# A change to a kernel

A Trainium2 kernel in Tile for eight cores. Each change is traced through the code before it is run; then its result is given, and at the end why.

## The inputs

From the reference program:

~~~python
D_MODEL = 1024
BATCH = 1
SEQ = 512
DEPTH = 2
N_HEADS = 4
HEAD_DIM = D_MODEL // N_HEADS
BLOCK = 128
D_FF = 2816
N_EXPERTS = 8
TOP_K = 2
D_FF_EXPERT = D_FF // 4
PLE_DIM = 256
N_A = DEPTH // 2
N_B = DEPTH - N_A
N_DENSE = (DEPTH + 1) // 2
N_MOE = DEPTH // 2
DEEPNORM_ALPHA = (2.0 * DEPTH) ** 0.25
DEEPNORM_BETA = (8.0 * DEPTH) ** -0.25
FORGET_BIAS_INIT = 2.0
LN_EPS = 1e-5
kernel_name = "yoco_stickbreak_fox_moe_deepnorm"
_drawn_inputs = setup_float32
def setup_float32(seed: int = 0) -> dict:
    key = jax.random.key(0)
    ks = jax.random.split(key, 20)
    d = D_MODEL
    f32 = jnp.float32
    sd = d ** -0.5
    beta = DEEPNORM_BETA
    nrm = lambda k, shape: jax.random.normal(k, shape, f32)
    x = nrm(ks[0], (BATCH, SEQ, d))
    p = nrm(ks[1], (DEPTH, BATCH, SEQ, PLE_DIM))
    qkv_col_scale = jnp.concatenate([jnp.ones((2 * d,), f32), jnp.full((d,), beta, f32)])
    a_w_qkv = nrm(ks[2], (N_A, d, 3 * d)) * sd * qkv_col_scale
    a_w_o = nrm(ks[3], (N_A, d, d)) * sd * beta
    kvf_col_scale = jnp.concatenate([jnp.ones((d,), f32), jnp.full((d,), beta, f32),
                                     jnp.ones((N_HEADS,), f32)])
    kvf_w = nrm(ks[4], (d, 2 * d + N_HEADS)) * sd * kvf_col_scale
    kvf_b_f = FORGET_BIAS_INIT + 0.1 * nrm(ks[5], (N_HEADS,))
    b_w_q = nrm(ks[6], (N_B, d, d)) * sd
    b_w_o = nrm(ks[7], (N_B, d, d)) * sd * beta
    ffn_w_gu = nrm(ks[8], (N_DENSE, d, 2 * D_FF)) * sd
    ffn_w_down = nrm(ks[9], (N_DENSE, D_FF, d)) * (D_FF ** -0.5) * beta
    moe_w_router = nrm(ks[10], (N_MOE, d, N_EXPERTS)) * sd
    moe_w_gu = nrm(ks[11], (N_MOE, N_EXPERTS, d, 2 * D_FF_EXPERT)) * sd
    moe_w_down = nrm(ks[12], (N_MOE, N_EXPERTS, D_FF_EXPERT, d)) * (D_FF_EXPERT ** -0.5) * beta
    ple_w_proj = nrm(ks[13], (DEPTH, PLE_DIM, d)) * (PLE_DIM ** -0.5) * beta
    ple_w_gate = nrm(ks[14], (DEPTH, d, d)) * sd
    ln_g = 1.0 + 0.02 * nrm(ks[15], (DEPTH, 2, d))
    ln_b = 0.02 * nrm(ks[16], (DEPTH, 2, d))
    return {"x": x, "p": p, "a_w_qkv": a_w_qkv, "a_w_o": a_w_o,
            "kvf_w": kvf_w, "kvf_b_f": kvf_b_f, "b_w_q": b_w_q, "b_w_o": b_w_o,
            "ffn_w_gu": ffn_w_gu, "ffn_w_down": ffn_w_down,
            "moe_w_router": moe_w_router, "moe_w_gu": moe_w_gu, "moe_w_down": moe_w_down,
            "ple_w_proj": ple_w_proj, "ple_w_gate": ple_w_gate,
            "ln_g": ln_g, "ln_b": ln_b}
def setup_float32(seed=0):
    import zlib
    import numpy as np
    out = dict(_drawn_inputs(seed))
    spreads = {}
    factors = {'kvf_b_f': 64.0}
    for name, (base, spread) in spreads.items():
        noise = np.random.default_rng([zlib.crc32(name.encode()), seed]).standard_normal(out[name].shape)
        drawn = base * np.exp(spread * noise) if base else spread * noise
        out[name] = jnp.asarray(drawn.astype(out[name].dtype))
    for name, factor in factors.items():
        out[name] = (out[name] * factor).astype(out[name].dtype)
    return out
def setup_inputs():
    return {k: jnp.asarray(v).astype(jnp.bfloat16) for k, v in setup_float32(0).items()}
~~~

## The kernel

This version passes the check below. Lines that stand in the diff are not repeated here, as marked.

~~~python
import numpy as np
import ml_dtypes
import concourse.bass as bass
from concourse import mybir
BF = mybir.dt.bfloat16
F32 = mybir.dt.float32
ACT = mybir.ActivationFunctionType
ALU = mybir.AluOpType
AX = mybir.AxisListType
PSUM = bass.MemoryType.PSUM
G8 = [list(range(8))]
ALPHA = float((2.0 * 2) ** 0.25)
EPS = 1e-5
SCALE = 1.0 / 16.0
NEG = -1.0e30
ALL8 = ("core_a", "core_b", "hbm")
def input_shard_spec():
    return {
        "p": (None, None, ALL8, None),
        "ffn_w_down": (None, ALL8, None),
        "moe_w_gu": (None, ALL8, None, None),
# ... lines 22 to 28 stand in the diff
    c[:, 256:384] = 1.0
# ... lines 30 to 35 stand in the diff
    for core in range(8):
        p = core % 2
        q = np.arange(64)
        tok = 64 * (q // 32) + 32 * p + q % 32
        out[core, :, 0:64] = (np.arange(128)[:, None] < tok[None, :])
        q = np.arange(128)
        tok = 64 * (q // 32) + 32 * p + q % 32
        out[core, :, 64:320] = np.where(np.arange(256)[None, :] <= tok[:, None], 0.0, NEG)
    return out.reshape(8 * 128, -1).astype(ml_dtypes.bfloat16)
def kernel(tc, ins, outs):
    nc = tc.nc
    out = outs[0]
    x = ins["x"][0]
    V, S, P, T = nc.vector, nc.scalar, nc.gpsimd, nc.tensor
    c_static = nc.inline_tensor(_static_consts(), "c_static")
    c_core = nc.inline_tensor(_core_consts(), "c_core")
    pid_s = nc.sync.partition_id()
    pid_v = nc.vector.partition_id()
    h_s = pid_s // 2
    p_v = pid_v % 2
    ctx = []
    LNEXP = "natural_log_exp_and_others"
    def order(a, b, cls=mybir.DependencyClass.NoSync):
        tc.add_manual_dep(a.ins, b.ins.name, mybir.DependencyInfo(cls, mybir.DependencyReason.DATA), reason="order")
        return a
    def gate_on(dmas, b):
        for d in dmas:
            order(d, b, mybir.DependencyClass.Sync)
    def pool(name, bufs=1, **kw):
        cm = tc.tile_pool(name=name, bufs=bufs, **kw)
        ctx.append(cm)
        return cm.__enter__()
    const = pool("const")
    wts = pool("wts")
# ... lines 70 to 84 stand in the diff
    def load(name, shape, src, tag=None):
        t = wts.tile(shape, BF, name=name, tag=tag or name)
        nc.sync.dma_start(out=t[:], in_=src)
        return t
    wqkv = ins["a_w_qkv"][0].rearrange("(k q) n -> q k n", q=128)
# ... lines 90 to 95 stand in the diff
    maskB = cc_t[:, 64:320]
# ... lines 97 to 106 stand in the diff
        return nc.sync.dma_start(out=out_, in_=in_)
    def load8(t, src, n=2):
        v = src.rearrange("(k q) n -> q k n", q=128)
        w = 8 // n
        return [dma(t[:, i * w:(i + 1) * w], v[:, i * w:(i + 1) * w]) for i in range(n)]
    wo_a = wts.tile([128, 8, 1024], BF, name="wo_a", tag="wo")
    load8(wo_a, ins["a_w_o"][0])
    wgu = wts.tile([128, 2, 8, 352], BF, name="wgu")
    gsrc = ins["ffn_w_gu"][0].rearrange("(k q) n -> q k n", q=128)
    for j in range(2):
        dma(wgu[:, j], gsrc[:, :, bass.ds(pid_s * 352 + 2816 * j, 352)])
    wdn = wts.tile([128, 3, 1024], BF, name="wdn")
    dsrc = ins["ffn_w_down"][0]
    dma(wdn[:, 0:2], dsrc[0:256].rearrange("(k q) n -> q k n", q=128))
    dma(wdn[0:96, 2], dsrc[256:352])
    wproj = {}
    def load_proj(i):
# ... lines 124 to 167 stand in the diff
            for k in range(2):
                T.matmul(b[:, m * 64:(m + 1) * 64], lhsT=wproj[l][:, k, m * 128:(m + 1) * 128], rhs=pT[:, l, k, :],
                         start=(k == 0), stop=(k == 1))
        t = act.tile([128, 512], F32, name=f"proj{l}")
        V.tensor_copy(t[:], b[:])
        return t
    OFF = [0, 256, 448, 576, 640]
    def proj_T(wt, rhs_of_k, n, dst, nm):
        for m in range(2):
            b = bank(nm)
            for k in range(8):
                T.matmul(b[:, 0:n], lhsT=wt[:, k, m * 128:(m + 1) * 128], rhs=rhs_of_k(k), start=(k == 0), stop=(k == 7))
            (V.tensor_copy if m == 0 else S.copy)(dst[:, m, :], b[:, 0:n])
# ... lines 181 to 187 stand in the diff
    zb = [bank("z0"), bank("z1")]
    zslot = [zb[0][:, 0:256], zb[0][:, 256:448], zb[1][:, 0:128], zb[1][:, 128:192]]
    for kb in range(4):
        for m in range(2):
            T.matmul(zslot[kb], lhsT=kT[:, m, kb * 128:(kb + 1) * 128], rhs=qT[:, m, kb * 64:256], start=(m == 0), stop=(m == 1))
    S.preload_act_table(ACT.Softplus)
    for b, lo, hi in ((zb[0], 0, 448), (zb[1], 448, 640)):
        n = hi - lo
        last = S.activation(spf[:, lo:hi], b[:, 0:n], ACT.Softplus, scale=SCALE)
        V.scalar_tensor_tensor(ls[:, lo:hi], b[:, 0:n], SCALE, spf[:, lo:hi], op0=ALU.mult, op1=ALU.subtract)
        P.tensor_copy(spb[:, lo:hi], spf[:, lo:hi])
    order(S.preload_act_table_set(LNEXP), last)
    for kb in range(4):
        V.tensor_tensor(spb[:, OFF[kb]:OFF[kb] + 64], spf[:, OFF[kb]:OFF[kb] + 64], maskA, op=ALU.mult)
    v_sb = act.tile([128, 4, 256], BF, name="v_sb", tag="v_sb")
    for c in range(4):
        b = bank("vp")
        for k in range(8):
            T.matmul(b[:, 0:256], lhsT=xT[:, k, c * 128:(c + 1) * 128], rhs=wa[2][:, k, :], start=(k == 0), stop=(k == 7))
        (V.tensor_copy if c % 2 == 0 else S.copy)(v_sb[:, c, :], b[:, 0:256])
    tb = [bank("t0"), bank("t1")]
    tslot = [tb[0][:, 0:256], tb[0][:, 256:448], tb[1][:, 0:128], tb[1][:, 128:192]]
    for kb in range(4):
        T.matmul(tslot[kb], lhsT=tri_tail, rhs=spb[:, OFF[kb]:OFF[kb + 1]], start=True, stop=(kb == 3))
        for j in range(kb + 1, 4):
            n = 256 - 64 * j
            T.matmul(tslot[kb][:, (j - kb) * 64:(j - kb) * 64 + n], lhsT=ones, rhs=spb[:, OFF[j]:OFF[j + 1]],
                     start=False, stop=(j == 3))
    aT = act.tile([128, 640], BF, name="aT")
    for b, lo, hi in ((tb[0], 0, 448), (tb[1], 448, 640)):
        V.tensor_tensor(ls[:, lo:hi], ls[:, lo:hi], b[:, 0:hi - lo], op=ALU.subtract)
        S.activation(aT[:, lo:hi], ls[:, lo:hi], ACT.Exp)
    for kb in range(4):
        V.tensor_tensor(aT[:, OFF[kb]:OFF[kb] + 64], aT[:, OFF[kb]:OFF[kb] + 64], maskA, op=ALU.mult)
    def attn_out(lhs, rhs_of, dst, nm):
        osend = act.tile([128, 8, 64], BF, name=nm)
        for m in range(2):
            b = bank("o")
            for kb in range(4):
                T.matmul(b[:, kb * 64:256], lhsT=lhs[:, kb, m * 128:(m + 1) * 128], rhs=rhs_of(kb),
                         start=(kb == 0), stop=(kb == 3))
# ... lines 229 to 284 stand in the diff
            w = min(128, ff - c * 128)
            bg, bu = bank("g"), bank("u")
            for k in range(8):
                i = T.matmul(bg[0:w, :], lhsT=gslice(k, c * 128, w), rhs=rview(src, k), start=(k == 0), stop=(k == 7))
            for k in range(8):
                T.matmul(bu[0:w, :], lhsT=uslice(k, c * 128, w), rhs=rview(src, k), start=(k == 0), stop=(k == 7))
            if c == 0:
                first_mm[0] = i
# ... lines 293 to 300 stand in the diff
            for m4 in range(4):
                m = half * 4 + m4
                b = bank("y")
                for c in range(nch):
                    w = min(128, ff - c * 128)
                    T.matmul(b[:, :], lhsT=wd[0:w, c, m * 128:(m + 1) * 128], rhs=hT[0:w, c], start=(c == 0), stop=(c == nch - 1))
                (V.tensor_copy if m % 2 == 0 else S.copy)(ys[:, :, m4 * 64:(m4 + 1) * 64],
# ... lines 308 to 321 stand in the diff
    wbv = wts.tile([128, 8, 257], BF, name="wbv", tag="wqkv2")
    wbq = wts.tile([128, 8, 256], BF, name="wbq", tag="wqkv0")
    bf_bc = const.tile([128, 1], BF, name="bf_bc")
    wrt = const.tile([128, 8, 8], BF, name="wrt")
    wo_b = wts.tile([128, 8, 1024], BF, name="wo_b", tag="wo")
    with nc.allow_non_contiguous_dma(reason="forget column"):
        gate_on([dma(wbv[:, :, 0:256], kvs[:, :, bass.ds(h_s * 256 + 1024, 256)]),
                 dma(wbv[:, :, 256:257], kvs[:, :, bass.ds(h_s + 2048, 1)]),
                 dma(wb[:], kvs[:, :, bass.ds(h_s * 256, 256)]),
                 dma(wbq[:], ins["b_w_q"][0].rearrange("(k q) n -> q k n", q=128)[:, :, bass.ds(h_s * 256, 256)]),
                 dma(bf_bc[:], ins["kvf_b_f"][None, bass.ds(h_s, 1)].to_broadcast([128, 1])),
# ... lines 333 to 374 stand in the diff
            wpg_b = wts.tile([128, 8, 1024], BF, name="wpg_b", tag="wpg")
            wmdn = wts.tile([128, 6, 1024], BF, name="wmdn")
            msrc = ins["moe_w_down"][0, 0]
            gate_on([dma(wmdn[:, 0:5], msrc[0:640].rearrange("(k q) n -> q k n", q=128)),
                     dma(wmdn[0:64, 5], msrc[640:704]),
                     *load8(wpg_b, ins["ple_w_gate"][1])], i)
        (V.tensor_copy if c % 2 == 0 else S.copy)(v2[:, c, :], b[:, 0:256])
    bff = const.tile([128, 1], F32, name="bff")
    V.tensor_copy(bff[:], bf_bc[:])
    V.tensor_scalar(ft[:], ft[:], bff[:, 0:1], None, op0=ALU.add)
    fa = act.tile([128, 4], F32, name="fa")
    S.activation(fa[:], ft[:], ACT.Abs)
    S.activation(fa[:], fa[:], ACT.Exp, scale=-1.0)
    S.activation(fa[:], fa[:], ACT.Ln, bias=1.0)
    fm = act.tile([128, 4], F32, name="fm")
    V.tensor_scalar(fm[:], ft[:], -1.0, 0.0, op0=ALU.mult, op1=ALU.max)
    V.tensor_tensor(fm[:], fm[:], fa[:], op=ALU.add)
    V.tensor_scalar(fm[:], fm[:], 16.0, None, op0=ALU.mult)
    lhi = act.tile([128, 4], BF, name="lhi")
    lhf = act.tile([128, 4], F32, name="lhf")
    llo = act.tile([128, 4], BF, name="llo")
    V.tensor_copy(lhi[:], fm[:])
    V.tensor_copy(lhf[:], lhi[:])
    V.tensor_tensor(llo[:], fm[:], lhf[:], op=ALU.subtract)
    lbc = act.tile([128, 4, 2, 128], BF, name="lbc", tag="lbc")
# ... lines 400 to 408 stand in the diff
    PT = act.tile([128, 640], BF, name="PT")
    for j in range(2):
        n = 256 * (j + 1)
        b = bank("zB")
        for m in range(2):
            T.matmul(b[:, 0:n], lhsT=qT2[:, m, j * 128:(j + 1) * 128], rhs=kT2[:, m, 0:n], start=(m == 0), stop=False)
        for c in range(2 * (j + 1)):
            for hl in range(2):
                T.matmul(b[:, c * 128:n], lhsT=lbc[:, c, hl, :], rhs=U[:, 0:n - c * 128], start=False, stop=False)
        T.matmul(b[:, n - 256:n], lhsT=ident, rhs=maskB, start=False, stop=True)
        mx = tmp.tile([128, 1], F32, name="mx", tag="mx")
        V.tensor_reduce(mx[:], b[:, 0:n], axis=AX.X, op=ALU.max)
        V.tensor_scalar(mx[:], mx[:], -SCALE, None, op0=ALU.mult)
        pe = act.tile([128, 512], F32, name="pe", tag="psg")
        sm = tmp.tile([128, 1], F32, name="sm", tag="sm")
        S.activation(pe[:, 0:n], b[:, 0:n], ACT.Exp, scale=SCALE, bias=mx[:, 0:1], accum_out=sm[:])
        V.reciprocal(sm[:], sm[:])
        pb = tmp.tile([128, 512], BF, name="pb", tag="pb")
        V.tensor_scalar(pb[:, 0:n], pe[:, 0:n], sm[:, 0:1], None, op0=ALU.mult)
        tpb = bank("ptp", BF)
        for kb in range(2 * (j + 1)):
            T.transpose(tpb[:, kb * 128:(kb + 1) * 128], pb[:, kb * 128:(kb + 1) * 128], ident)
        for kb in range(2 * (j + 1)):
            q0 = max(64 * kb, 128 * j)
            w = 128 * (j + 1) - q0
# ... lines 434 to 450 stand in the diff
    sel = act.tile([64, 8], BF, name="sel")
    V.tensor_scalar(sel[:], lg[:], srt[:, 1:2], None, op0=ALU.is_ge)
    b = bank("pos")
    T.matmul(b[0:64, 0:8], lhsT=sc[0:64, 384:448], rhs=sel[:], start=True, stop=True)
    T.matmul(b[:, 8:16], lhsT=ones[0:64, :], rhs=sel[:], start=True, stop=True)
    posm = act.tile([64, 8], F32, name="posm")
    V.tensor_tensor(posm[:], b[0:64, 0:8], sel[:], op=ALU.mult)
    slot = act.tile([64, 4, 8, 16], BF, name="slot", tag="kT")
    def slots(c):
# ... lines 460 to 466 stand in the diff
            for k in range(2):
                T.matmul(b[:, k * 256:(k + 1) * 256], lhsT=x3tok[:, (k2 * 2 + k) * 128:(k2 * 2 + k + 1) * 128],
                         rhs=slot[:, 2 * h:2 * h + 2].rearrange("t c e s -> t e c s"), start=True, stop=True)
            (V.tensor_copy if k2 % 2 == 0 else S.copy)(
                xsend[h][:, :, k2 * 64:(k2 + 1) * 64].rearrange("q e (k s) -> q e k s", s=32),
                b[:, :].rearrange("q (k e s) -> q e k s", k=2, e=8))
        a2a(xd[h], xsend[h])
    slots(0)
    slots(1)
    dispatch(0)
    V.tensor_copy(xsend[1][:, :, 256:264], b[:, 8:16].unsqueeze(2).to_broadcast([128, 8, 8]))
# ... lines 478 to 483 stand in the diff
    S.activation(num[:], num[:], ACT.Exp)
    den = act.tile([64, 1], F32, name="den")
    V.tensor_scalar(den[:], num[:, 8:9], 1.0, None, op0=ALU.add)
    V.reciprocal(den[:], den[:])
    gt = act.tile([64, 8], BF, name="gt")
    V.tensor_scalar(gt[:], num[:, 0:8], den[:, 0:1], None, op0=ALU.mult)
    gslot = act.tile([64, 4, 128], BF, name="gslot", tag="qT")
    V.tensor_tensor(gslot[:].rearrange("t c (e s) -> t c e s", s=16), slot[:],
# ... lines 492 to 498 stand in the diff
    yret = [yA_r[i // 2][:].rearrange("q r f -> q (r f)")[:, (i % 2) * 1024:(i % 2) * 1024 + 1024] for i in range(4)]
    ysend = [tmp.tile([128, 2, 1024], BF, name=f"ysend{h}", tag="ys") for h in range(2)]
    def expert_h(h):
        for c in range(6):
            w = min(128, 704 - c * 128)
            bg, bu = bank("g"), bank("u")
            for bb, o in ((bg, 0), (bu, 704)):
                for k in range(8):
                    T.matmul(bb[0:w, 0:256], lhsT=wmgu[:, k, o + c * 128:o + c * 128 + w],
                             rhs=xd[h][:, :, k * 32:(k + 1) * 32].rearrange("q r (c s) -> q c r s", s=16),
                             start=(k == 0), stop=(k == 7))
            sg = tmp.tile([128, 256], BF, name="sg", tag="sg")
            last = S.activation(sg[0:w], bg[0:w, 0:256], ACT.Silu)
            V.tensor_tensor(hB[0:w, h, c], bu[0:w, 0:256], sg[0:w], op=ALU.mult)
        return last
    def expert_y(h, send):
        for c2 in range(2):
            for n in range(2):
                b = bank("y")
                for c in range(6):
                    w = min(128, 704 - c * 128)
                    T.matmul(b[:, :], lhsT=hB[0:w, h, c, c2 * 128:(c2 + 1) * 128], rhs=wmdn[0:w, c, n * 512:(n + 1) * 512],
                             start=(c == 0), stop=(c == 5))
                (V.tensor_copy if n == 0 else S.copy)(ysend[h][:, c2, n * 512:(n + 1) * 512], b[:, :])
            if send:
# ... lines 524 to 530 stand in the diff
    ET = mybir.EngineType
    fv = nc.values_load(flag[:], engines=(ET.PE, ET.Activation, ET.DVE), min_val=0, max_val=64)
    with tc.If(fv > 32):
        expert_h(1)
        expert_y(1, False)
    S.preload_act_table_set(LNEXP)
# ... lines 537 to 560 stand in the diff
~~~

## The check

Each version is built for the chip and then run in the instruction-level simulator with its race detector on. The run must end, and the outputs must be finite and agree with the reference within bounds. A version can fail by a data race, a semaphore race, a deadlock, NaN or inf, wrong values, a read of memory that it has not written, or a refusal by the build. The simulator fills memory that was never written with NaN and refuses most reads of bytes that still belong to an earlier tile. Tile gives a tile its slot at its first write; tiles of one tag take their slots in the order in which the code first writes them, while other ready work may be reordered; a deadlock over slots is found when the kernel is built.

## Change 1, to the kernel above

~~~diff
--- before.py
+++ after.py
@@ -22,7 +22,7 @@
         "moe_w_down": (None, ALL8, None, None),
     }
 def _static_consts():
-    c = np.zeros((128, 128 * 5 + 64), np.float32)
+    c = np.zeros((128, 128 * 6 + 64), np.float32)
     i = np.arange(128)
     c[:, 0:128] = np.eye(128)
     c[:, 128:256] = (i[:, None] > i[None, :])
@@ -30,6 +30,7 @@
     c[:, 384:512] = (i[:, None] <= i[None, :])
     c[:, 512:640] = 1.0
     c[:, 640:704] = np.arange(1, 65)[None, :]
+    c[:, 704:832] = 1.0 / 1024.0
     return c.astype(ml_dtypes.bfloat16)
 def _core_consts():
     out = np.zeros((8, 128, 64 + 256), np.float32)
@@ -70,15 +71,18 @@
     act = pool("act")
     tmp = pool("tmp", bufs=2)
     ex = pool("ex")
-    ps = pool("ps", bufs=8, space=PSUM)
+    ps = pool("ps", bufs=6, space=PSUM)
+    psz = pool("psz", bufs=2, space=PSUM)
     def bank(name="bank", dt=F32):
         n = 512 if dt == F32 else 1024
         return ps.tile([128, n], dt, name=name, tag="bank")
-    sc = const.tile([128, 704], BF, name="sc")
-    nc.sync.dma_start(out=sc[:], in_=c_static[:, :])
-    ident = sc[:, 0:128]
+    sc = const.tile([128, 832], BF, name="sc")
+    ident_t = const.tile([128, 128], BF, name="ident_t")
+    nc.sync.dma_start(out=ident_t[:], in_=c_static[:, 0:128])
+    ident = ident_t[:, :]
     tri_tail = sc[:, 128:256]
     ones = sc[:, 256:384]
+    ones_avg = sc[:, 704:832]
     x_sb = act.tile([128, 4, 1024], BF, name="x_sb", tag="big8")
     for c in range(4):
         nc.sync.dma_start(out=x_sb[:, c, :], in_=x[c * 128:(c + 1) * 128, :])
@@ -90,6 +94,7 @@
     wa = [wts.tile([128, 8, 256], BF, name=f"wa{j}", tag=f"wqkv{j}") for j in range(3)]
     for j in (1, 0, 2):
         nc.sync.dma_start(out=wa[j][:], in_=wqkv[:, :, bass.ds(h_s * 256 + 1024 * j, 256)])
+    nc.sync.dma_start(out=sc[:], in_=c_static[:, :])
     cc_t = const.tile([128, 320], BF, name="cc_t")
     nc.sync.dma_start(out=cc_t[:], in_=c_core[bass.ds(pid_s * 128, 128), :])
     maskA = cc_t[:, 0:64]
@@ -97,10 +102,6 @@
     lnp = const.tile([64, 128], BF, name="lnp")
     for j, nm in enumerate(("ln_g", "ln_b")):
         nc.sync.dma_start(out=lnp[j * 32:(j + 1) * 32, :], in_=ins[nm].rearrange("i j (k q) -> (i j k) q", q=128))
-    lng = const.tile([128, 2, 2, 2, 8], F32, name="lng")
-    b = bank("tp", BF)
-    T.transpose(b[:, 0:64], lnp[:], sc[0:64, 0:64])
-    V.tensor_copy(lng[:].rearrange("q a i j k -> q (a i j k)"), b[:, 0:64])
     p_sb = act.tile([64, 2, 256], BF, name="p_sb")
     nc.sync.dma_start(out=p_sb[:], in_=ins["p"][:, 0].rearrange("l t c -> t l c"))
     def dma(out_, in_):
@@ -124,44 +125,36 @@
         wproj[i] = wts.tile([128, 2, 1024], BF, name=f"wproj{i}", tag="wproj")
         return [dma(wproj[i][:], ins["ple_w_proj"][i].rearrange("(k q) n -> q k n", q=128))]
     load_proj(0)
-    onesf = const.tile([128, 128], F32, name="onesf")
-    V.memset(onesf[:], 1.0 / 1024.0)
     def exch(name, shape, dt=BF):
         return ex.tile(shape, dt, name=name)
     oA_r = exch("oA_r", [128, 8, 64])
-    x1_r = exch("x1_r", [128, 8, 520])
+    x1_r = [exch(f"x1_r{h}", [128, 8, 256 + 8 * h]) for h in range(2)]
     yA_r = [exch(f"yA_r{i}", [128, 8, 256]) for i in range(2)]
-    x2_r = exch("x2_r", [128, 8, 512])
+    x2_r = [exch(f"x2_r{h}", [128, 4, 512]) for h in range(2)]
     oB_r = exch("oB_r", [128, 8, 64])
-    allbufs = [oA_r, x1_r, *yA_r, x2_r, oB_r]
-    ccm = tc.collective(replica_groups=G8, shared_outs=[b[:] for b in allbufs], sems=15)
+    allbufs = [oA_r, *x1_r, *yA_r, *x2_r, oB_r]
+    ccm = tc.collective(replica_groups=G8, shared_outs=[b[:] for b in allbufs], sems=19)
     cc = ccm.__enter__()
     semi = iter(cc.sems)
     def a2a(dst, src, pat="R p S f -> S p R f"):
         sm = next(semi)
         inc = cc.remote_dma_broadcast_einops(dst[:], src[:], remote_sem=sm, rearrange=pat)
         cc.wait_inc(sm, inc, acquire=[dst[:]])
-    def allg(dst, src):
+    def allg(dst, src, pat="R p f -> S p R f"):
         sm = next(semi)
-        inc = cc.remote_dma_broadcast_einops(dst[:], src[:], remote_sem=sm, repeat="R p f -> S p R f")
+        inc = cc.remote_dma_broadcast_einops(dst[:], src[:], remote_sem=sm, repeat=pat)
         cc.wait_inc(sm, inc, acquire=[dst[:]])
     xT = act.tile([128, 8, 512], BF, name="xT", tag="xT")
-    for k in range(8):
+    for c in range(4):
         b = bank("tp", BF)
-        for c in range(4):
-            T.transpose(b[:, c * 128:(c + 1) * 128], x_sb[:, c, k * 128:(k + 1) * 128], ident)
-        (V.tensor_copy if k % 2 == 0 else S.copy)(xT[:, k, :], b[:, 0:512])
-    xqT = act.tile([128, 8, 256], BF, name="xqT", tag="xq")
-    V.tensor_copy(xqT[:].rearrange("q k (m s) -> q k m s", s=32),
-                  xT[:].rearrange("q k (m s) -> q k m s", s=64)[:, :, :, bass.ds(p_v * 32, 32)])
-    x0 = act.tile([128, 8, 64], F32, name="x0")
-    V.tensor_copy(x0[:], xT[:, :, bass.ds(pid_v * 64, 64)])
-    pT = act.tile([128, 2, 2, 64], BF, name="pT")
-    b = bank("tp", BF)
-    for l in range(2):
-        for k in range(2):
-            T.transpose(b[:, (l * 2 + k) * 64:(l * 2 + k + 1) * 64], p_sb[:, l, k * 128:(k + 1) * 128], sc[0:64, 0:64])
-    V.tensor_copy(pT[:].rearrange("q l k t -> q (l k t)"), b[:, 0:256])
+        for k in range(8):
+            T.transpose(b[:, k * 128:(k + 1) * 128], x_sb[:, c, k * 128:(k + 1) * 128], ident)
+        V.tensor_copy(xT[:, 0:4, c * 128:(c + 1) * 128], b[:, 0:512].rearrange("q (k t) -> q k t", t=128))
+        S.copy(xT[:, 4:8, c * 128:(c + 1) * 128], b[:, 512:1024].rearrange("q (k t) -> q k t", t=128))
+    pid_t = nc.tensor.partition_id()
+    p_t = pid_t % 2
+    def own_q(xk):
+        return xk.rearrange("q (m s) -> q m s", s=64)[:, :, bass.ds(p_t * 32, 32)]
     def ple_proj(l):
         b = bank("proj")
         for m in range(8):
@@ -181,7 +174,7 @@
     kT = act.tile([128, 2, 512], BF, name="kT", tag="kT")
     proj_T(wa[1], lambda k: xT[:, k, :], 512, kT, "kTp")
     qT = act.tile([128, 2, 256], BF, name="qT", tag="qT")
-    proj_T(wa[0], lambda k: xqT[:, k, :], 256, qT, "qTp")
+    proj_T(wa[0], lambda k: own_q(xT[:, k, :]), 256, qT, "qTp")
     spf = act.tile([128, 640], F32, name="spf")
     spb = act.tile([128, 640], BF, name="spb")
     ls = act.tile([128, 640], F32, name="ls")
@@ -229,56 +222,96 @@
             (V.tensor_copy if m == 0 else S.copy)(osend[:, :, m * 32:(m + 1) * 32],
                                                   b[:, 0:256].rearrange("q (s t) -> q s t", t=32))
         a2a(dst, osend)
+    x0 = act.tile([128, 512], F32, name="x0", tag="xf")
+    V.tensor_copy(x0[:].rearrange("q (k t) -> q k t", t=64), xT[:, :, bass.ds(pid_v * 64, 64)])
+    lng = const.tile([128, 2, 2, 2, 8], F32, name="lng")
+    b = bank("tp", BF)
+    T.transpose(b[:, 0:64], lnp[:], ident[0:64, 0:64])
+    V.tensor_copy(lng[:].rearrange("q a i j k -> q (a i j k)"), b[:, 0:64])
+    pT = act.tile([128, 2, 2, 64], BF, name="pT")
+    b = bank("tp", BF)
+    for l in range(2):
+        for k in range(2):
+            T.transpose(b[:, (l * 2 + k) * 64:(l * 2 + k + 1) * 64], p_sb[:, l, k * 128:(k + 1) * 128], ident[0:64, 0:64])
+    V.tensor_copy(pT[:].rearrange("q l k t -> q (l k t)"), b[:, 0:256])
     attn_out(v_sb, lambda kb: aT[:, OFF[kb]:OFF[kb + 1]], oA_r, "oA_s")
     first_mm = [None]
-    def wo_mm(wo, src):
-        b = bank("mix")
+    def hv(t, h):
+        return t[:, h * 256:(h + 1) * 256].rearrange("q (k t) -> q k t", t=64)
+    def zbanks(xf, nm):
+        hi = act.tile([128, 512], BF, name=nm + "hi", tag="rhi")
+        lo = act.tile([128, 512], BF, name=nm + "lo", tag="rlo")
+        S.mul(hi[:], xf[:], ALPHA)
+        V.scalar_tensor_tensor(lo[:], xf[:], ALPHA, hi[:], op0=ALU.mult, op1=ALU.subtract)
+        bs = []
+        for h in range(2):
+            b = psz.tile([128, 512], F32, name="zz", tag="zz")
+            T.matmul(b[:, 0:256], lhsT=ident, rhs=hi[:, h * 256:(h + 1) * 256], start=True, stop=False)
+            T.matmul(b[:, 0:256], lhsT=ident, rhs=lo[:, h * 256:(h + 1) * 256], start=False, stop=False)
+            bs.append(b)
+        return bs
+    def wo_mm(bs, wo, src):
         r = src[:].rearrange("q (h p) (m t) -> q h m p t", p=2, m=2)
         for n in range(8):
             for k in range(8):
-                i = T.matmul(b[:, n * 64:(n + 1) * 64], lhsT=wo[:, k, n * 128:(n + 1) * 128], rhs=r[:, k // 2, k % 2],
-                             start=(k == 0), stop=(k == 7))
+                i = T.matmul(bs[n // 4][:, (n % 4) * 64:(n % 4 + 1) * 64], lhsT=wo[:, k, n * 128:(n + 1) * 128],
+                             rhs=r[:, k // 2, k % 2], start=False, stop=(k == 7 and n % 4 == 3))
                 if n == 0 and k == 0:
                     first_mm[0] = i
-        return b
-    def layer_norm(parts, res, i, j, nm, nxt):
-        zz = act.tile([128, 8, 2, 64], F32, name="zz", tag="xq")
-        for b, k0, k1 in parts:
-            V.scalar_tensor_tensor(zz[:, k0:k1, 0], res[:, k0:k1], ALPHA,
-                                   b[:, 0:(k1 - k0) * 64].rearrange("q (k t) -> q k t", t=64), op0=ALU.mult, op1=ALU.add)
-            S.activation(zz[:, k0:k1, 1], zz[:, k0:k1, 0], ACT.Square)
+    def layer_norm(bs, i, j, nm, nxt):
+        eng = (V, P)
+        def par(a, h):
+            return lng[:, a, i, j, 4 * h:4 * h + 4].unsqueeze(2).to_broadcast([128, 4, 64])
+        def bc(t):
+            return t.unsqueeze(1).to_broadcast([128, 4, 64])
+        zs = act.tile([128, 8, 2, 64], BF, name="zs", tag="zs")
+        zg = [act.tile([128, 4, 64], F32, name=f"zg{h}", tag=f"zg{h}") for h in range(2)]
         st = bank("st")
-        for k in range(8):
-            T.matmul(st[:, 0:128], lhsT=onesf[:], rhs=zz[:, k], start=(k == 0), stop=(k == 7))
-        mv = tmp.tile([128, 128], F32, name="mv", tag="mv")
-        V.tensor_copy(mv[:], st[:, 0:128])
-        mean, e2 = mv[:, 0:64], mv[:, 64:128]
+        for h in range(2):
+            src = bs[h][:, 0:256].rearrange("q (k t) -> q k t", t=64)
+            V.tensor_copy(zs[:, 4 * h:4 * h + 4, 0], src)
+            S.activation(zs[:, 4 * h:4 * h + 4, 1], src, ACT.Square)
+            V.tensor_tensor(zg[h][:], src, par(0, h), op=ALU.mult)
+            for k in range(4 * h, 4 * h + 4):
+                T.matmul(st[:, 0:128], lhsT=ones_avg, rhs=zs[:, k], start=(k == 0), stop=(k == 7))
+        mean = tmp.tile([128, 64], F32, name="mean", tag="mean")
+        msq = tmp.tile([128, 64], F32, name="msq", tag="msq")
         rs = tmp.tile([128, 64], F32, name="rs", tag="rs")
-        nm_ = tmp.tile([128, 64], F32, name="nmr", tag="nmr")
-        V.tensor_tensor(rs[:], mean, mean, op=ALU.mult)
-        V.tensor_tensor(rs[:], e2, rs[:], op=ALU.subtract)
+        mg = [tmp.tile([128, 4, 64], F32, name=f"mg{h}", tag=f"mg{h}") for h in range(2)]
+        S.activation(msq[:], st[:, 0:64], ACT.Square)
+        V.tensor_copy(mean[:], st[:, 0:64])
+        P.tensor_tensor(mg[1][:], bc(mean), par(0, 1), op=ALU.mult)
+        V.tensor_tensor(rs[:], st[:, 64:128], msq[:], op=ALU.subtract)
         V.tensor_scalar(rs[:], rs[:], 0.0, EPS, op0=ALU.max, op1=ALU.add)
         S.activation(rs[:], rs[:], ACT.Ln)
         last = S.activation(rs[:], rs[:], ACT.Exp, scale=-0.5)
         order(S.preload_act_table(nxt), last)
-        V.tensor_tensor(nm_[:], mean, rs[:], op=ALU.mult)
-        zf = act.tile([128, 8, 64], F32, name=nm + "f", tag="res" + nm[0])
-        zb16 = act.tile([128, 512], BF, name=nm + "b", tag="resb" + nm[0])
-        V.tensor_tensor(zf[:], zz[:, :, 0], rs[:].unsqueeze(1).to_broadcast([128, 8, 64]), op=ALU.mult)
-        V.tensor_tensor(zf[:], zf[:], nm_[:].unsqueeze(1).to_broadcast([128, 8, 64]), op=ALU.subtract)
-        for k in range(8):
-            V.tensor_scalar(zf[:, k], zf[:, k], lng[:, 0, i, j, k:k + 1], lng[:, 1, i, j, k:k + 1], op0=ALU.mult, op1=ALU.add)
-        V.tensor_copy(zb16[:].rearrange("q (k t) -> q k t", t=64), zf[:])
-        return zb16, zf
-    mixA = wo_mm(wo_a, oA_r)
+        V.tensor_tensor(mg[0][:], bc(mean), par(0, 0), op=ALU.mult)
+        xb = []
+        for h in range(2):
+            eng[h].tensor_tensor(zg[h][:], zg[h][:], mg[h][:], op=ALU.subtract)
+            eng[h].tensor_tensor(zg[h][:], zg[h][:], bc(rs), op=ALU.mult)
+            t = act.tile([128, 256], BF, name=f"{nm}b{h}", tag=f"xb{h}")
+            eng[h].tensor_tensor(t[:].rearrange("q (k t) -> q k t", t=64), zg[h][:], par(1, h), op=ALU.add)
+            xb.append(t)
+        def full():
+            xf = act.tile([128, 512], F32, name=nm + "f", tag="xf")
+            for h in range(2):
+                P.tensor_tensor(hv(xf, h), zg[h][:], par(1, h), op=ALU.add)
+            return xf
+        return xb, full
+    zA = zbanks(x0, "x0")
+    wo_mm(zA, wo_a, oA_r)
     wpg_a = wts.tile([128, 8, 1024], BF, name="wpg_a", tag="wpg")
     gate_on(load8(wpg_a, ins["ple_w_gate"][0]), first_mm[0])
-    x1b, x1f = layer_norm([(mixA, 0, 8)], x0, 0, 0, "x1", ACT.Silu)
-    allg(x1_r[:, :, 0:512], x1b)
+    x1b, x1full = layer_norm(zA, 0, 0, "x1", ACT.Silu)
+    for h in range(2):
+        allg(x1_r[h][:, :, 0:256], x1b[h])
+    zA = zbanks(x1full(), "x1")
     projA = ple_proj(0)
     def rview(t, k):
-        return t[:, :, k * 64:(k + 1) * 64]
-    def swiglu(gslice, uslice, ff, src, wd, dst, nm, gate=None):
+        return t[k // 4][:, :, (k % 4) * 64:(k % 4 + 1) * 64]
+    def swiglu(gslice, uslice, ff, src, wd, dst, nm):
         nch = (ff + 127) // 128
         hT = act.tile([128, nch, 512], BF, name=nm + "h", tag="xT")
         for c in range(nch):
@@ -293,8 +326,6 @@
             sg = tmp.tile([128, 512], BF, name="sg", tag="sg")
             last = S.activation(sg[0:w], bg[0:w, :], ACT.Silu)
             V.tensor_tensor(hT[0:w, c], bu[0:w, :], sg[0:w], op=ALU.mult)
-            if gate is not None:
-                V.tensor_tensor(hT[0:w, c], hT[0:w, c], gate()[0:w], op=ALU.mult)
         order(S.preload_act_table_set(LNEXP), last)
         for half in range(2):
             ys = tmp.tile([128, 8, 256], BF, name="ys", tag="ys")
@@ -308,14 +339,10 @@
                                                           b[:, :].rearrange("q (s t) -> q s t", t=64))
             a2a(dst[half], ys)
     first_rs = [None]
-    def rsum(src):
-        parts = []
-        for half in range(2):
-            b = bank("rs")
+    def rsum(bs, src):
+        for h in range(2):
             for r in range(8):
-                first_rs[0] = T.matmul(b[:, 0:256], lhsT=ident, rhs=src[half][:, r, :], start=(r == 0), stop=(r == 7))
-            parts.append((b, half * 4, half * 4 + 4))
-        return parts
+                first_rs[0] = T.matmul(bs[h][:, 0:256], lhsT=ident, rhs=src[h][:, r, :], start=False, stop=(r == 7))
     swiglu(lambda k, c, w: wgu[:, 0, k, c:c + w], lambda k, c, w: wgu[:, 1, k, c:c + w], 352, x1_r, wdn, yA_r, "fA")
     kvs = ins["kvf_w"].rearrange("(k q) n -> q k n", q=128)
     wb = wts.tile([128, 8, 256], BF, name="wbk", tag="wqkv1")
@@ -333,42 +360,42 @@
                  dma(wrt[:], ins["moe_w_router"][0].rearrange("(k q) n -> q k n", q=128)),
                  *load_proj(1),
                  *load8(wo_b, ins["b_w_o"][0])], first_mm[0])
-    rsA = rsum(yA_r)
+    rsum(zA, yA_r)
     wmgu = wts.tile([128, 8, 1408], BF, name="wmgu")
     gate_on(load8(wmgu, ins["moe_w_gu"][0, 0]), first_rs[0])
-    y1b, y1f = layer_norm(rsA, x1f, 0, 1, "y1", ACT.Sigmoid)
-    def ple(wg, yb, yf, proj, nm):
-        b = bank("pg")
-        for n in range(8):
-            for k in range(8):
-                T.matmul(b[:, n * 64:(n + 1) * 64], lhsT=wg[:, k, n * 128:(n + 1) * 128], rhs=yb[:, k * 64:(k + 1) * 64],
-                         start=(k == 0), stop=(k == 7))
-        sg = act.tile([128, 512], F32, name="psg", tag="psg")
-        last = S.activation(sg[:], b[:], ACT.Sigmoid)
-        order(S.preload_act_table_set(LNEXP), last)
-        V.tensor_tensor(sg[:], sg[:], proj[:], op=ALU.mult)
-        of = act.tile([128, 8, 64], F32, name=nm + "f", tag="plef")
-        V.tensor_tensor(of[:].rearrange("q k t -> q (k t)"), sg[:], yf[:].rearrange("q k t -> q (k t)"), op=ALU.add)
-        ob = act.tile([128, 512], BF, name=nm + "b")
-        V.tensor_copy(ob[:], of[:].rearrange("q k t -> q (k t)"))
-        return ob, of
-    x2b, x2f = ple(wpg_a, y1b, y1f, projA, "x2")
-    allg(x2_r, x2b)
+    y1b, y1full = layer_norm(zA, 0, 1, "y1", ACT.Sigmoid)
+    def ple(wg, yb, yfull, proj, nm, after):
+        yf = yfull()
+        xf = act.tile([128, 512], F32, name=nm + "f", tag="plef")
+        for h in range(2):
+            b = bank("pg")
+            for n in range(4 * h, 4 * h + 4):
+                for k in range(8):
+                    T.matmul(b[:, (n % 4) * 64:(n % 4 + 1) * 64], lhsT=wg[:, k, n * 128:(n + 1) * 128],
+                             rhs=yb[k // 4][:, (k % 4) * 64:(k % 4 + 1) * 64], start=(k == 0), stop=(k == 7))
+            cs = slice(h * 256, (h + 1) * 256)
+            sg = tmp.tile([128, 256], F32, name="psg", tag="psg")
+            last = S.activation(sg[:], b[:, 0:256], ACT.Sigmoid)
+            if h == 1:
+                order(S.preload_act_table_set(LNEXP), last)
+            V.tensor_tensor(sg[:], sg[:], proj[:, cs], op=ALU.mult)
+            ob = act.tile([128, 256], BF, name=f"{nm}b{h}", tag=f"plb{h}")
+            V.tensor_tensor(ob[:], sg[:], yf[:, cs], op=ALU.add)
+            after(h, ob)
+            P.tensor_tensor(xf[:, cs], sg[:], yf[:, cs], op=ALU.add)
+        return xf
+    x2f = ple(wpg_a, y1b, y1full, projA, "x2",
+              lambda h, ob: allg(x2_r[h], ob[:].rearrange("q (k t) -> q k t", t=64), "R p k t -> S p k (R t)"))
+    zB = zbanks(x2f, "x2")
     projB = ple_proj(1)
-    xq2 = act.tile([128, 8, 8, 32], BF, name="xq2", tag="xq")
-    V.tensor_copy(xq2[:].rearrange("q k m s -> q m k s"),
-                  x2_r[:].rearrange("q m (k s) -> q m k s", s=64)[:, :, :, bass.ds(p_v * 32, 32)])
-    x2c = act.tile([128, 8, 8, 64], BF, name="x2c", tag="big8")
-    for c in range(4):
-        (V.tensor_copy if c % 2 == 0 else P.tensor_copy)(
-            x2c[:, :, 2 * c:2 * c + 2, :].rearrange("q k r t -> q r k t"),
-            x2_r[:, 2 * c:2 * c + 2, :].rearrange("q r (k t) -> q r k t", t=64))
+    def x2k(k):
+        return x2_r[k // 4][:, k % 4, :]
     v2 = act.tile([128, 4, 256], BF, name="v2", tag="v_sb")
     ft = act.tile([128, 4], F32, name="ft")
     for c in range(4):
         b = bank("vp")
         for k in range(8):
-            T.matmul(b[:, 0:257], lhsT=x2c[:, k, 2 * c:2 * c + 2].rearrange("q r t -> q (r t)"), rhs=wbv[:, k, :],
+            T.matmul(b[:, 0:257], lhsT=x2k(k)[:, c * 128:(c + 1) * 128], rhs=wbv[:, k, :],
                      start=(k == 0), stop=(k == 7))
         i = V.tensor_copy(ft[:, c:c + 1], b[:, 256:257])
         if c == 0:
@@ -400,9 +427,9 @@
     for j, t in enumerate((lhi, llo)):
         V.tensor_copy(lbc[:, :, j, :], t[:].unsqueeze(2).to_broadcast([128, 4, 128]))
     kT2 = act.tile([128, 2, 512], BF, name="kT2", tag="kT")
-    proj_T(wb, lambda k: rview(x2_r, k), 512, kT2, "kTp")
+    proj_T(wb, x2k, 512, kT2, "kTp")
     qT2 = act.tile([128, 2, 256], BF, name="qT2", tag="qT")
-    proj_T(wbq, lambda k: xq2[:, k].rearrange("q m s -> q (m s)"), 256, qT2, "qTp")
+    proj_T(wbq, lambda k: own_q(x2k(k)), 256, qT2, "qTp")
     U = const.tile([128, 512], BF, name="U")
     V.tensor_copy(U[:, 0:128], sc[:, 384:512])
     V.memset(U[:, 128:512], 1.0)
@@ -434,17 +461,18 @@
             V.tensor_copy(PT[:, OFF[kb] + q0 - 64 * kb:OFF[kb] + q0 - 64 * kb + w],
                           tpb[:, kb * 128 + q0 - 128 * j:kb * 128 + q0 - 128 * j + w])
     attn_out(v2, lambda kb: PT[:, OFF[kb]:OFF[kb + 1]], oB_r, "oB_s")
-    mixB = wo_mm(wo_b, oB_r)
-    x3b, x3f = layer_norm([(mixB, 0, 8)], x2f, 1, 0, "x3", ACT.Silu)
+    wo_mm(zB, wo_b, oB_r)
+    x3b, x3full = layer_norm(zB, 1, 0, "x3", ACT.Silu)
+    x3k = [x3b[k // 4][:, (k % 4) * 64:(k % 4 + 1) * 64] for k in range(8)]
     b = bank("rt")
     for k in range(8):
-        T.matmul(b[0:64, 0:8], lhsT=x3b[:, k * 64:(k + 1) * 64], rhs=wrt[:, k, :], start=(k == 0), stop=(k == 7))
+        T.matmul(b[0:64, 0:8], lhsT=x3k[k], rhs=wrt[:, k, :], start=(k == 0), stop=(k == 7))
     lg = act.tile([64, 8], F32, name="lg")
     V.tensor_copy(lg[:], b[0:64, 0:8])
     x3tok = act.tile([64, 1024], BF, name="x3tok", tag="v_sb")
     bt = bank("xtk", BF)
     for k in range(8):
-        T.transpose(bt[0:64, k * 128:(k + 1) * 128], x3b[:, k * 64:(k + 1) * 64], ident)
+        T.transpose(bt[0:64, k * 128:(k + 1) * 128], x3k[k], ident)
     S.copy(x3tok[:], bt[0:64, :])
     srt = act.tile([64, 8], F32, name="srt")
     V.max(srt[:], lg[:])
@@ -460,7 +488,7 @@
         V.tensor_tensor(slot[:, c], sc[0:64, 640 + c * 16:656 + c * 16].unsqueeze(1).to_broadcast([64, 8, 16]),
                         posm[:].unsqueeze(2).to_broadcast([64, 8, 16]), op=ALU.is_equal)
     xsend = [wts.tile([128, 8, 256], BF, name="xs0", tag="wqkv0"), act.tile([128, 8, 264], BF, name="xs1", tag="big8")]
-    xd = [x1_r[:, :, 0:256], x1_r[:, :, 256:520]]
+    xd = [x1_r[0][:], x1_r[1][:]]
     def dispatch(h):
         for k2 in range(4):
             b = bank("xd")
@@ -478,6 +506,7 @@
     slots(2)
     slots(3)
     dispatch(1)
+    zB = zbanks(x3full(), "x3")
     num = act.tile([64, 9], F32, name="num")
     V.tensor_scalar(num[:, 0:8], lg[:], srt[:, 0:1], None, op0=ALU.subtract)
     V.tensor_tensor(num[:, 8:9], srt[:, 1:2], srt[:, 0:1], op=ALU.subtract)
@@ -492,7 +521,7 @@
                     gt[:].unsqueeze(1).unsqueeze(3).to_broadcast([64, 4, 8, 16]), op=ALU.mult)
     b = bank("gT", BF)
     for c in range(4):
-        T.transpose(b[:, c * 64:(c + 1) * 64], gslot[:, c], sc[0:64, 0:64])
+        T.transpose(b[:, c * 64:(c + 1) * 64], gslot[:, c], ident[0:64, 0:64])
     gT = act.tile([128, 4, 64], BF, name="gT")
     V.tensor_copy(gT[:].rearrange("q c t -> q (c t)"), b[:, 0:256])
     hB = act.tile([128, 2, 6, 256], BF, name="hB", tag="xT")
@@ -524,7 +553,7 @@
                 a2a(yret[2 * h + c2], ysend[h][:, c2], "R (S s) f -> S (R s) f")
     P.memset(ysend[1][:], 0.0)
     mxc = act.tile([1, 1], F32, name="mxc")
-    V.tensor_reduce(mxc[:], x1_r[0:1, :, 512], axis=AX.X, op=ALU.max)
+    V.tensor_reduce(mxc[:], x1_r[1][0:1, :, 256], axis=AX.X, op=ALU.max)
     flag = act.tile([1, 1], mybir.dt.int32, name="flag")
     V.tensor_copy(flag[:], mxc[:])
     last = expert_h(0)
@@ -537,24 +566,25 @@
     for c2 in range(2):
         a2a(yret[2 + c2], ysend[1][:, c2], "R (S s) f -> S (R s) f")
     expert_y(0, True)
-    b = bank("moe")
     for n in range(8):
         for c in (2, 3, 0, 1):
-            T.matmul(b[:, n * 64:(n + 1) * 64], lhsT=yret[c][:, n * 128:(n + 1) * 128], rhs=gT[:, c],
-                     start=(c == 2), stop=(c == 1))
-    y2b, y2f = layer_norm([(b, 0, 8)], x3f, 1, 1, "y2", ACT.Sigmoid)
-    ob, of = ple(wpg_b, y2b, y2f, projB, "fo")
-    b = bank("otp", BF)
-    for k in range(8):
-        T.transpose(b[0:64, k * 128:(k + 1) * 128], ob[:, k * 64:(k + 1) * 64], ident)
-    fin = act.tile([64, 1024], BF, name="fin")
-    V.tensor_copy(fin[:, 0:512], b[0:64, 0:512])
-    S.copy(fin[:, 512:1024], b[0:64, 512:1024])
-    allg(x1_r[0:64, :, 0:512], fin[:, 0:512])
-    allg(x2_r[0:64], fin[:, 512:1024])
+            T.matmul(zB[n // 4][:, (n % 4) * 64:(n % 4 + 1) * 64], lhsT=yret[c][:, n * 128:(n + 1) * 128], rhs=gT[:, c],
+                     start=False, stop=(c == 1 and n % 4 == 3))
+    y2b, y2full = layer_norm(zB, 1, 1, "y2", ACT.Sigmoid)
+    fin_r = [x1_r[0][0:64], x1_r[1][0:64, :, 0:256], x2_r[0][0:64].rearrange("q k (a f) -> q (k a) f", f=256),
+             x2_r[1][0:64].rearrange("q k (a f) -> q (k a) f", f=256)]
+    def emit(h, ob):
+        b = bank("otp", BF)
+        for k in range(4):
+            T.transpose(b[0:64, k * 128:(k + 1) * 128], ob[:, k * 64:(k + 1) * 64], ident)
+        for q in range(2):
+            fin = act.tile([64, 256], BF, name=f"fin{h}{q}")
+            (V.tensor_copy if q == 0 else S.copy)(fin[:], b[0:64, q * 256:(q + 1) * 256])
+            allg(fin_r[2 * h + q], fin)
+    ple(wpg_b, y2b, y2full, projB, "fo", emit)
     ccm.__exit__(None, None, None)
     fo = out[0].rearrange("(r t) d -> t r d", t=64)
-    nc.sync.dma_start(out=fo[:, :, 0:512], in_=x1_r[0:64, :, 0:512])
-    nc.sync.dma_start(out=fo[:, :, 512:1024], in_=x2_r[0:64])
+    for q in range(4):
+        nc.sync.dma_start(out=fo[:, :, q * 256:(q + 1) * 256], in_=fin_r[q])
     for cm in reversed(ctx):
         cm.__exit__(None, None, None)
~~~

### Trace

1. Hunks in order.
 - `c` widens to 832 columns; 704:832 hold 1/1024.
 - PSUM splits into `ps` (6) and `psz` (2). `ident_t` is a new tile, and `sc` is loaded after `wa`.
 - The `lng`, `pT` and `x0` code moves behind the first attention; `onesf` goes.
 - `x1_r` and `x2_r` are halved; semaphores go 15 to 19.
 - `xT` is built by token block; `own_q` slices it on the PE.
 - `zbanks` puts ALPHA times the residual into PSUM. `wo_mm`, `rsum` and the MoE sum accumulate there.
 - `layer_norm` is rewritten over V and P. `ple` works by halves. `x2c` and `xq2` go. The output is sent in four pieces.

2. Constants. 128*6+64 = 832, equal to the `sc` tile and to 704+128. 1/1024 is a power of two, exact in bf16. The slices `tri_tail` and `ones_avg` are taken before the `sc` DMA, but a slice is only a view. The DMA precedes the first instruction using them. `zslot` likewise slices banks before their first write. The early transposes use `ident_t`, which has its own DMA. Closed.

3. PSUM space: 6+2 = 8 banks, each tile 2 KiB. Is six enough for `bank`? The longest holder is `pos`, read by `V.tensor_copy(xsend[1][:, :, 256:264], b[:, 8:16]...)` after `dispatch(0)`, which takes four more banks. That is five, and each of the four is freed by its own copy. `zb` plus a `vp` is three; `tb` is two. No cycle.

4. `xT`. For c=0, eight transposes fill b[:, 0:1024]; V copies k 0..3 and S k 4..7. c=3 covers tokens 384:512, so all of `xT` is written. Transposes are contiguous 128-element bf16 runs, so pairs are aligned words. V and S read one bank; Tile's bank tracking serializes them.

5. `own_q`: [128,512] becomes [128,8,64], then ds(p_t*32,32) gives 8*32 = 256 columns, matching n=256. The offset is at most 32, in bounds. It steps within a partition, and the register belongs to the PE, which issues the matmul. For x2, `x2_r[h][:, k, :]` is ordered (R t), token R*64+t, so the same slice applies.

6. Accumulation flags. The Trainium skill's PSUM page says `first_mm` clears bits over the whole bank and later matmuls add where bits are set. In `zbanks`, the `hi` matmul has start=True over 0:256, setting those bits; `lo` adds. Nothing else uses that bank until released. In `wo_mm` n=0 goes to bs[0] 0:64, n=3 to 192:256, n=4 to bs[1] 0:64, n=7 to 192:256, all start=False inside 0:256. `rsum` adds eight 256-wide blocks per bank. The MoE sum places n likewise. Does the missing stop on n%4<3 matter? The page says `last_mm` has no observable effect. Closed for the hardware.

7. Slot turnover of `zz`. x0's pair is last read by `layer_norm` (copy, Square, `zg`). The x1 pair is first written after `x1full()`, which depends on those reads. y1 reads free it for x2's pair; x3 follows x3's norm. No holder needs a later pair, so no cycle. The last pair stays live across `tc.If` in its own pool.

8. `layer_norm` operands. P touches `mg[1]`, `mean`, `rs`, `zg[1]`, `lng`: all SBUF. `rs = st - msq` and `zg = src*par` have one PSUM input each. Every two-SBUF-input V op starts at partition 0 for both. `st` gets start at k=0 and stop at k=7 across both halves. Algebra: (z*g - mean*g)*rs + b is right. Statistics come from bf16 z and squares summed in fp32 over 1024 features; rounding averages out and the maximum with 0 protects Ln. `hi`+`lo` carries the residual at about 16 bits.
 `bc(mean)` calls `unsqueeze` on a tile rather than on `tile[:]`. No printed passing line does that, so the builder's acceptance is not shown and stays a small risk.

9. Tags with one slot. `xf`: x0, x1f, y1f, x3f, y2f, each consumed before the next write. `zg0/1`: x1's are read by `x1full`, called before y1's norm; x3's by `x3full` before y2's. `xb`: y1b waits for the x1b sends. `plef`: x2f is read by `zbanks` long before the last `ple`. `x0` reads `xT` ahead of swiglu's `hT`, which shares the tag. No stale read.

10. Exchanges. Counted after: oA 1, x1 2, yA 2, x2 2, oB 1, dispatch 2, yret 4, fin 4 = 18 of 19; the old count is 14 of 15. Each has its own semaphore, so no increment can satisfy another's wait. If P holds waits in order, do its new adds block a send? In `ple`, half 1 of `ob` needs `yf`, written by P before half 0's send. Every core sends half 0 without depending on a later half, so it cannot lock.

11. Remote overwrites. `fin` goes into `x1_r` on another core that may be reading it as `xd`. The sender needs all four `yret`, and each core sends those after `expert_h(0)` and the conditional second part. `x2_r` reads feed oB, earlier still. Dispatch onto `x1_r` follows oB from all cores, which follows their swiglu. Closed.

12. Shapes. `xd` is [128,8,256] and [128,8,264], as `xsend`. The flag column 512 becomes column 256 of `x1_r[1]`, filled by 256:264. `fin_r[2]`: [64,4,512] to [64,8,256], strides merge. emit(0) covers features 0:512 and emit(1) the rest, matching the four output DMAs.

13. SBUF bytes per partition, small tiles at 32. const: 1664+256+640+256+256+32+128+32+1024 = 4288. wts: 4096+4096+4128+16384+11264+6144+4096+16384+22528+12288 = 101408. ex: 1024+8320+8192+8192+1024 = 26752. act: 57600, including `big8` 8192, `xT` 8192, new norm tiles and four `fin`. tmp: 2*(1024+4096+768+2048+1024+64+1024) = 20096. Sum 210144 against about 208 KiB: about 2,700 spare. The old layout was roughly 1.5 KiB smaller. It fits on this sum, if narrowly.

14. Activation tables: two Sigmoids per `ple`, with the LNEXP preload ordered after the second. Square and copy are filler in every set, and the Trainium skill's ScalarE page says a load is placed before every activation that needs one.

15. Weighing. No fault is certain. The riskiest new access is accumulation into long-lived `zz` banks, closed by `start=True, stop=False` on the `hi` matmul over exactly 0:256. Residual risks are the narrow SBUF margin and `bc` on a bare tile, both build matters. The forecast is a pass.

Verdict before the run: it passes the check (chance of passing: 80 in 100).

### Result

The version passed the check.

## Why change 1 passed

A near version deadlocked:

~~~text
concourse.bass_interp.DeadlockException: Deadlock detected!
Tile g_1362 (needed by I-1361, BassTileConditionalBlock from kernel.py::562) is waiting for a slot of tag 'bank' of pool 'ps' (bufs=8); only 2 of that tag's slots are held (by zz_1191, zz_1194), but this control-flow block can't start until as many are free as its body uses.
If the tiles on a line above must be live at the same time, raise bufs= for their tag or give some of them another tag.
Core 0, ins I-1521, InstRemoteDMABroadcastHostgenTriggerAnt from kernel.py::141 deadlocked waiting for instruction I-1495, InstTensorCopy from kernel.py::551 to complete in instruction I-1521
[cut]
~~~

From that version to this one:

~~~diff
--- before.py
+++ after.py
@@ -72,5 +72,6 @@
     tmp = pool("tmp", bufs=2)
     ex = pool("ex")
-    ps = pool("ps", bufs=8, space=PSUM)
+    ps = pool("ps", bufs=6, space=PSUM)
+    psz = pool("psz", bufs=2, space=PSUM)
     def bank(name="bank", dt=F32):
         n = 512 if dt == F32 else 1024
@@ -102,5 +103,4 @@
     for j, nm in enumerate(("ln_g", "ln_b")):
         nc.sync.dma_start(out=lnp[j * 32:(j + 1) * 32, :], in_=ins[nm].rearrange("i j (k q) -> (i j k) q", q=128))
-    lng = const.tile([128, 2, 2, 2, 8], F32, name="lng")
     p_sb = act.tile([64, 2, 256], BF, name="p_sb")
     nc.sync.dma_start(out=p_sb[:], in_=ins["p"][:, 0].rearrange("l t c -> t l c"))
@@ -246,5 +246,5 @@
         bs = []
         for h in range(2):
-            b = bank("zz")
+            b = psz.tile([128, 512], F32, name="zz", tag="zz")
             T.matmul(b[:, 0:256], lhsT=ident, rhs=hi[:, h * 256:(h + 1) * 256], start=True, stop=False)
             T.matmul(b[:, 0:256], lhsT=ident, rhs=lo[:, h * 256:(h + 1) * 256], start=False, stop=False)
@@ -256,5 +256,5 @@
             for k in range(8):
                 i = T.matmul(bs[n // 4][:, (n % 4) * 64:(n % 4 + 1) * 64], lhsT=wo[:, k, n * 128:(n + 1) * 128],
-                             rhs=r[:, k // 2, k % 2], start=False, stop=(k == 7))
+                             rhs=r[:, k // 2, k % 2], start=False, stop=(k == 7 and n % 4 == 3))
                 if n == 0 and k == 0:
                     first_mm[0] = i
@@ -570,5 +570,5 @@
         for c in (2, 3, 0, 1):
             T.matmul(zB[n // 4][:, (n % 4) * 64:(n % 4 + 1) * 64], lhsT=yret[c][:, n * 128:(n + 1) * 128], rhs=gT[:, c],
-                     start=False, stop=(c == 1))
+                     start=False, stop=(c == 1 and n % 4 == 3))
     y2b, y2full = layer_norm(zB, 1, 1, "y2", ACT.Sigmoid)
     fin_r = [x1_r[0][0:64], x1_r[1][0:64, :, 0:256], x2_r[0][0:64].rearrange("q k (a f) -> q (k a) f", f=256),
~~~

The riskiest place is the pair made by `zB = zbanks(x3full(), "x3")`. It is opened before `with tc.If(fv > 32):`. It is released only after the sum over `yret` and the reads in `layer_norm(zB, 1, 1, ...)`, both of which come after the If. The pair therefore stays live across the whole control-flow block.

The near version took the pair with `bank("zz")`, from the pool and tag that the block itself uses. Inside the block, `expert_h(1)` writes 12 bank tiles and `expert_y(1, False)` writes 4. The message names the holders, `zz_1191` and `zz_1194`, in a tag of 8 slots. It also states the deciding rule: the block "can't start until as many are free as its body uses". Six slots were free, so the body's need is more than six, likely all eight. The pair cannot be freed until code after the block has run, so the wait never ends.

Here `psz.tile(..., tag="zz")` puts the pair in its own two slots, and the block's tiles rotate through the six of `ps`. No `bank` tile opened before the If is needed after it, since `pos` and `gT` are copied out earlier. All six can come free. The 6 + 2 split still makes eight banks.

On a chip. No chip run of this version is shown, and a pass in the simulator leaves that open.

The trace in hindsight. The forecast was right. Step 7 came nearest, with "stays live across `tc.If` in its own pool", but it did not say that the block needs its slots free at the start. Step 3 closed "No cycle" without counting the block's 12 + 4 tiles, and step 15 ranked the accumulation flags first.

Step 1 is false in "moves behind the first attention": that code stands before `attn_out(v_sb, ...`. Step 14's "Square and copy are filler in every set" goes beyond the ScalarE page, which names relu, copy, identity and abs.

The byte sum (210144, about 2,700 spare, old layout 1536 smaller) and the 18 of 19 semaphores recount correctly. Step 8's list of what P touches is incomplete: P also reads `zg[0]` in `full()` and writes `xf` and the second `xb` tile, all of them in SBUF, so its conclusion holds. The pass settles step 8's doubt about `bc` on a bare tile and step 13's margin.

To carry over. When a change keeps a PSUM tile live across a `tc.If`, check that its pool and tag are not the ones the block's body takes, or that the tag still has as many slots free beside it as the body uses, because by the message the block starts only when as many slots are free as its body uses.
